# A change to a kernel

A Trainium2 kernel in raw Bass. Each change is traced through the code before it is run; then its result is given, and at the end why.

## The inputs

From the reference program:

~~~python
D_MODEL = 1024
BATCH = 1
SEQ = 256
DEPTH = 1
DEC_BATCH = 8
DEC_SEQ = 16
PAST_LEN = 512
CHUNK = 64
D_CONV_A = D_MODEL
D_CONV_B = D_MODEL
K_A = 3
K_B = 31
N_GROUPS = 4
EXPERTS_PER_GROUP = 8
N_EXPERTS = N_GROUPS * EXPERTS_PER_GROUP
TOP_K_IN_GROUP = 2
D_EXPERT = D_MODEL // 2
RMS_EPS = 1e-6
LN_EPS = 1e-5
SPLITS = (D_CONV_A, 2 * D_CONV_A, 3 * D_CONV_A, 3 * D_CONV_A + D_CONV_B, 3 * D_CONV_A + 2 * D_CONV_B)
IN_COLS = 3 * D_CONV_A + 2 * D_CONV_B + 2 * D_MODEL
kernel_name = "hybrid_shortconv_conformer_hmoe_stream_step"
_drawn_inputs = setup_inputs
def setup_inputs(seed: int = 0) -> dict:
    key = jax.random.key(seed)
    ks = jax.random.split(key, 32)
    f32 = jnp.float32
    nrm = lambda k, shape, s: jax.random.normal(k, shape, f32) * s
    L = DEPTH
    return {
        "x_prompt": nrm(ks[0], (BATCH, SEQ, D_MODEL), 1.0),
        "x_sample": nrm(ks[1], (DEC_BATCH, DEC_SEQ, D_MODEL), 1.0),
        "cache_conv_a": nrm(ks[2], (L, DEC_BATCH, K_A - 1, D_CONV_A), 1.0),
        "cache_conv_b": nrm(ks[3], (L, DEC_BATCH, K_B - 1, D_CONV_B), 1.0),
        "norm1_g": 1.0 + nrm(ks[4], (L, D_MODEL), 0.02),
        "w_in": nrm(ks[5], (L, D_MODEL, IN_COLS), D_MODEL ** -0.5),
        "gate_b": nrm(ks[6], (L, 2 * D_MODEL), 0.02),
        "conv_a_w": nrm(ks[7], (L, K_A, D_CONV_A), K_A ** -0.5),
        "w_out_a": nrm(ks[8], (L, D_CONV_A, D_MODEL), D_CONV_A ** -0.5),
        "conv_b_w": nrm(ks[9], (L, K_B, D_CONV_B), K_B ** -0.5),
        "conv_b_b": nrm(ks[10], (L, D_CONV_B), 0.02),
        "ln_b_g": 1.0 + nrm(ks[11], (L, D_CONV_B), 0.02),
        "ln_b_b": nrm(ks[12], (L, D_CONV_B), 0.02),
        "w_out_b": nrm(ks[13], (L, D_CONV_B, D_MODEL), D_CONV_B ** -0.5),
        "b_out_b": nrm(ks[14], (L, D_MODEL), 0.02),
        "w_o": nrm(ks[15], (L, D_MODEL, D_MODEL), D_MODEL ** -0.5),
        "norm2_g": 1.0 + nrm(ks[16], (L, D_MODEL), 0.02),
        "router_group_w": nrm(ks[17], (L, D_MODEL, N_GROUPS), D_MODEL ** -0.5),
        "router_group_b": nrm(ks[18], (L, N_GROUPS), 0.01),
        "router_expert_w": nrm(ks[19], (L, D_MODEL, N_EXPERTS), D_MODEL ** -0.5),
        "router_expert_b": nrm(ks[20], (L, N_EXPERTS), 0.01),
        "exp_w_gate": nrm(ks[21], (L, N_EXPERTS, D_MODEL, D_EXPERT), D_MODEL ** -0.5),
        "exp_w_up": nrm(ks[22], (L, N_EXPERTS, D_MODEL, D_EXPERT), D_MODEL ** -0.5),
        "exp_w_down": nrm(ks[23], (L, N_EXPERTS, D_EXPERT, D_MODEL), D_EXPERT ** -0.5),
        "final_norm_g": 1.0 + nrm(ks[24], (D_MODEL,), 0.02),
    }
def setup_inputs(seed=0):
    import zlib
    import numpy as np
    out = dict(_drawn_inputs(seed))
    spreads = {}
    factors = {'gate_b': 4.36,
     'ln_b_g': 10.735,
     'ln_b_b': 4.188,
     'b_out_b': 3.543,
     'router_group_b': 14.795,
     'router_expert_b': 11.376,
     'final_norm_g': 8.146,
     'norm2_g': 2.94}
    for name, (base, spread) in spreads.items():
        noise = np.random.default_rng([zlib.crc32(name.encode()), seed]).standard_normal(out[name].shape)
        drawn = base * np.exp(spread * noise) if base else spread * noise
        out[name] = __import__('jax').numpy.asarray(drawn.astype(out[name].dtype))
    for name, factor in factors.items():
        out[name] = (out[name] * factor).astype(out[name].dtype)
    return out
~~~

## The kernel

This version passes the check below. Parts that the changes do not touch are left out, as marked.

~~~python
from contextlib import ExitStack
import concourse.bass as bass
from concourse import mybir
F32 = mybir.dt.float32
F32R = mybir.dt.float32r
I32 = mybir.dt.int32
U32 = mybir.dt.uint32
BF16 = mybir.dt.bfloat16
ALU = mybir.AluOpType
ACT = mybir.ActivationFunctionType
AX = mybir.AxisListType
P = 128
def trunk_program(nc, x_prompt, x_sample, cache_a, cache_b, norm1_g, w_in, gate_b, conv_a_w, w_out_a, conv_b_w,
                  conv_b_b, ln_b_g, ln_b_b, w_out_b, b_out_b, w_o, norm2_g, group_w, group_b, expert_w, expert_b,
                  w_gate, w_up, w_down, final_g, y_prompt, y_sample, new_a_prompt, new_a_sample, new_b_prompt,
                  new_b_sample):
    D = x_prompt.shape[2]
    NP = x_prompt.shape[1]
    NS, TS = x_sample.shape[0], x_sample.shape[1]
    N = NP + NS * TS
    NT = N // P
    KB = D // P
    KA_TAPS, KB_TAPS = conv_a_w.shape[1], conv_b_w.shape[1]
    HA, HB = KA_TAPS - 1, KB_TAPS - 1
    NE, DE = w_gate.shape[1], w_gate.shape[3]
    NG = group_w.shape[2]
    EPG = NE // NG
    HK = DE // P
    T = 64
    TQ = T // 2
    QE = DE // 2
    HALF = 512
    RING = 6
    MAX_ITEMS = NE + 2 * N // T
    R = NG + NE
    BIG = 1.0e30
    PA = HA + NP
    SA = HA + TS
    PB, SB = HB + NP, HB + TS
    WA, WB = PA + NS * SA, PB + NS * SB
    SECTION = {"B": 0, "C": 1, "H": 2, "GA": 3, "GB": 4, "gA": 5, "gB": 6}
    CHUNKS = [("GB", 0), ("GA", 0), ("GB", 1), ("GA", 1), ("C", 0), ("H", 0), ("C", 1), ("H", 1), ("B", 0),
              ("B", 1), ("Wa", 0), ("Wa", 1), ("gA", 0), ("gA", 1), ("gB", 0), ("gB", 1), ("Wb", 0), ("Wb", 1),
              ("Wo", 0), ("Wo", 1)]
    NCH = len(CHUNKS)
    GROUPS = []
# ... lines 47 to 49 left out
    UNITS = 2 * NCH
    UK = KB // 2
    NW = 3
    BY_ACT = ("GB", "C", "Wa", "gA", "gB")
    CHUNK_END = [1 + max(i for i, x in enumerate(GROUPS) if x[2] == q) for q in range(NCH)]
    NBANK = 4
    def group(s, m):
        return [i for i, x in enumerate(GROUPS) if x[0] == s and x[1] == m][0]
    AUX = [("vec", 0, "dve")]
# ... lines 59 to 61 left out
    OUT_TILES = ["ap", "as", "bp", "bs0", "bs1"]
    AUX += [("new", j, "act") for j in range(2 * len(OUT_TILES))]
    AUX += [("mean", 0, "dve"), ("var", 0, "dve")]
    AUX += [("x2T", j, "act" if j % 2 else "dve") for j in range(2 * NT)]
    AUX += [("logit", i, "dve") for i in range(NT)]
    AUX += [("pos", 0, "dve"), ("table", 0, "dve"), ("quarters", 0, "dve")]
    AUX += [("spread", j, "act") for j in range(4)]
    HEAD = 6
    PRODUCTS = {q: [] for q in range(NCH)}
# ... lines 71 to 77 left out
    NPS = 4
    SLICES = {2: 4, 3: 5, 4: 4, 5: 5, 6: 4, 7: 5, 8: 4, 9: 5, 10: 5, 11: 5, 12: 5, 13: 5}
    MEAN_AT, VAR_AT, NEW_AT = 13, 14, 9
    def aux(name, j=0):
        return AUX.index([a for a in AUX if a[0] == name and a[1] == j][0])
    V_N1, V_GATE, V_CA, V_CB = 0, 1, 3, 3 + KA_TAPS
    V_CBB = V_CB + KB_TAPS
    V_LNG, V_LNB, V_BO, V_N2 = V_CBB + 1, V_CBB + 2, V_CBB + 3, V_CBB + 4
    NV = V_N2 + 1
    with ExitStack() as ctx:
        def sb(name, shape, dt=F32):
            return ctx.enter_context(nc.sbuf_tensor(name, shape, dt))
        def sem(name):
            return ctx.enter_context(nc.semaphore(name))
        bank = [ctx.enter_context(nc.psum_tensor(f"bank{i}", [P, 512], F32)) for i in range(8)]
# ... lines 93 to 96 left out
        def at(name, shape, dt, offset):
            return nc.alloc_sbuf_tensor_at(name, shape, dt, offset=offset)
        UNIT = 4 * UK * HALF
        ACTS = 4 * KB * N
# ... lines 101 to 110 left out
        cva_lo = at("cva_lo", [P, KB, N], F32R, same_at + ACTS)
        cvb = at("cvb", [P, KB, N], F32, same_at + 2 * ACTS)
        cvb_lo = at("cvb_lo", [P, KB, N], F32R, same_at + 2 * ACTS)
        n_tok = at("n_tok", [P, NT, D], F32, same_at + 3 * ACTS)
# ... lines 115 to 120 left out
        ua = sb("ua", [P, KB * WA])
# ... lines 122 to 129 left out
        ident = sb("ident", [P, P])
        ones = sb("ones", [P, P])
        ones_b = sb("ones_b", [P, P], BF16)
        before_b = sb("before_b", [P, P], BF16)
# ... lines 134 to 147 left out
        def ua_new(m, tap):
            s = ua_k[:, m, PA:WA].rearrange("p (s n) -> p s n", s=NS)
            return ua_k[:, m, tap:tap + NP], s[:, :, tap:tap + TS]
        def ub_new(m, tap):
            s = ub_k[:, m, PB:WB].rearrange("p (s n) -> p s n", s=NS)
            return ub_k[:, m, tap:tap + NP], s[:, :, tap:tap + TS]
        def both(t):
            return t[:, 0:NP], t[:, NP:N].rearrange("p (s n) -> p s n", s=NS)
        sq = ua[:, 0:KB * N].rearrange("p (k n) -> p k n", k=KB)
        gf = ub[:, D:2 * D]
        junk = ub[:, 2 * D:3 * D]
        rw = ub[:, 3 * D:3 * D + KB * R].rearrange("p (k r) -> p k r", k=KB)
        ua_b, cva_b = ua[:, :].bitcast(BF16), cva[:, :, :].rearrange("p k n -> p (k n)").bitcast(BF16)
        parts = [x.rearrange("p (i d) -> p i d", d=D) for x in
                 (ua_b[:, 0:NT * D], ua_b[:, NT * D:2 * NT * D], cva_b[:, 0:NT * D])]
        pick = cvb[:, 0, 0:NT * T // 2].bitcast(BF16).rearrange("p (i t) -> p i t", i=NT)
        xe = cvb[:, 1:3, :].rearrange("p k n -> p (k n)")[:, 0:KB * T].rearrange("p (k t) -> p k t", k=KB)
        sig = cvb[:, 3:5, :].rearrange("p k n -> p (k n)")[T:2 * T, 0:DE]
        hid = cvb[:, 5:7, :].rearrange("p k n -> p (k n)")[0:T, 0:DE]
        hidT = cvb[:, 7, 0:HK * T].rearrange("p (k t) -> p k t", k=HK)
        diagonal = x2T[:, 0:4, :]
        spread_rows = x2T[:, 4:8, :]
        at_slot = cva[:, 5:7, :]
        rt = tmp[:, :, :].rearrange("p k n -> p (k n)")
        cols = [0]
        def scratch(n, rows=P):
            a = rt[0:rows, cols[0]:cols[0] + n]
            cols[0] += n
            return a
        x_in = sem("x_in")
        vec_in = sem("vec_in")
        cache_in = sem("cache_in")
        rw_in = sem("rw_in")
        rw_scaled = sem("rw_scaled")
        rstd_ready = sem("rstd_ready")
        g_in = sem("g_in")
        unit_in = [sem(f"unit_in{i}") for i in range(NW)]
        hi_ready = sem("hi_ready")
        lo_ready = sem("lo_ready")
        half_done = sem("half_done")
        x_hi_ready = sem("x_hi_ready")
        conv_first = sem("conv_first")
        product_ready = sem("product_ready")
        product_added = sem("product_added")
        in_hi_ready = sem("in_hi_ready")
        in_lo_ready = sem("in_lo_ready")
        v_done = sem("v_done")
        added = sem("added")
        merged_hi_ready = sem("merged_hi_ready")
        merged_lo_ready = sem("merged_lo_ready")
        weights_in = [[sem(f"weights_in{i}_{h}") for h in range(2)] for i in range(RING)]
        consts = sem("consts")
        zero_ready = sem("zero_ready")
        hist_zero = sem("hist_zero")
        ssq_ready = sem("ssq_ready")
        root_in = sem("root_in")
        root_out = sem("root_out")
        normed = sem("normed")
        grp_done = sem("grp_done")
        act_grp = sem("act_grp")
        dve_grp = sem("dve_grp")
        aux_done = sem("aux_done")
        act_aux = sem("act_aux")
        dve_aux = sem("dve_aux")
        conv_b_ops = sem("conv_b_ops")
        conv_a_ops = sem("conv_a_ops")
        dve_chain = sem("dve_chain")
        centred = sem("centred")
        squared = sem("squared")
        scaled = sem("scaled")
        gate_a_merged = sem("gate_a_merged")
        stage_out = [sem(f"stage_out{i}") for i in range(2)]
        tails_ready = sem("tails_ready")
        masks_ready = sem("masks_ready")
        exp_in = sem("exp_in")
        exp_out = sem("exp_out")
        counts_ready = sem("counts_ready")
        tables_ready = sem("tables_ready")
        picked = sem("picked")
        pick_half = sem("pick_half")
        rem_ready = sem("rem_ready")
        gathered = sem("gathered")
        xe_ready = sem("xe_ready")
        gate_up_clear = sem("gate_up_clear")
        gate_up_half = sem("gate_up_half")
        gate_up_done = sem("gate_up_done")
        hid_turned = sem("hid_turned")
        hidT_ready = sem("hidT_ready")
        part_ready = [sem(f"part{i}_ready") for i in range(3)]
        rest_ready = sem("rest_ready")
        sig_ready = sem("sig_ready")
        hid_ready = sem("hid_ready")
        down_half = sem("down_half")
        down_done = sem("down_done")
        y_ready = sem("y_ready")
        slots_ready = sem("slots_ready")
        coefs_ready = sem("coefs_ready")
        diagonal_ready = sem("diagonal_ready")
        own_slot_ready = sem("own_slot_ready")
        back_part = sem("back_part")
        coef_half = sem("coef_half")
        slot_coef_ready = sem("slot_coef_ready")
        y_hi_ready = sem("y_hi_ready")
        back_ready = sem("back_ready")
        combined = sem("combined")
        tile_added = sem("tile_added")
        y_out = sem("y_out")
        def wait_group_read(eng, g):
            by_act = GROUPS[g][0] in BY_ACT
            n = sum((x[0] in BY_ACT) == by_act for x in GROUPS[:g + 1])
            eng.wait_ge(act_grp if by_act else dve_grp, n)
        def wait_aux_read(eng, a):
            n = sum(x[2] == AUX[a][2] for x in AUX[:a + 1])
            eng.wait_ge(act_aux if AUX[a][2] == "act" else dve_aux, n)
        def wait_unit_used(eng, u):
            if u % 2:
                eng.wait_ge(grp_done, CHUNK_END[u // 2])
            else:
                eng.wait_ge(half_done, u // 2 + 1)
        def product_number(kind, m, tap):
            order = [x for q in range(NCH) for x in PRODUCTS[q]]
            return order.index((kind, m, tap)) + 1
# ... lines 270 to 275 left out
        def wide(slot):
            return ring[slot][:, :].rearrange("p (k c) -> p k c", k=KB)
        def deep(slot):
            return ring[slot][:, :].rearrange("p (k c) -> p k c", k=HK)
# ... lines 280 to 303 left out
        OUT_ROWS = [HA, NS * HA, HB, NS // 2 * HB, NS // 2 * HB]
        nbs = new_b_sample.rearrange("l s h d -> (l s h) d")
        OUT_DST = [new_a_prompt.rearrange("l b h d -> (l b h) d"), new_a_sample.rearrange("l s h d -> (l s h) d"),
                   new_b_prompt.rearrange("l b h d -> (l b h) d"), nbs[0:NS // 2 * HB, :], nbs[NS // 2 * HB:, :]]
        OWN_FIRST = 3 + P // TQ
        PRODUCT_COUNT = sum(len(x) for x in PRODUCTS.values())
        CONV_B_OPS = KB * (2 * KB_TAPS - HEAD)
        ACT_AUX_NEW = sum(x[2] == "act" for x in AUX[:aux("mean")])
        WO_LAST = [[i for i, x in enumerate(GROUPS) if x == ("Wo", t, NCH - 1)][0] for t in range(NT)]
        XE = bank[0][:, 0:KB * T]
        HT = bank[2][:, 0:HK * T]
        Y = bank[3]
        def gate_and_up(second):
            return bank[1 + second][:, second * QE:(second + 1) * QE]
        def back(t):
            return bank[4 + 2 * (t % 2)], bank[5 + 2 * (t % 2)]
        block = ctx.enter_context(nc.Block())
        @block.sync
        def _(sp):
# ... lines 323 to 332 left out
            def expert_weights(e, par, first):
                for c, h in ((0, 0), (1, 0), (0, 1), (1, 1), (2, 0), (2, 1)):
# ... lines 335 to 345 left out
                    sp.dma_start(dst[:, blocks, :], src[e, :, blocks, :] if first else
                                 src[bass.ds(e, 1), :, blocks, :].rearrange("e p k c -> p (e k) c"))\
                      .then_inc(weights_in[slot][h], 16)
            expert_weights(0, 0, True)
            expert_weights(1, 1, True)
            sp.wait_ge(tables_ready, 3)
            with sp.Fori(1, NE // 2) as pair:
# ... lines 353 to 356 left out
        def _(pool):
            pool.memset(zero[:], 0.0).then_inc(zero_ready, 1)
            pool.memset(ident[:], 0.0).then_inc(consts, 1)
            pool.memset(ones[:], 1.0).then_inc(consts, 1)
            pool.memset(ones_b[:], 1.0).then_inc(consts, 1)
            pool.wait_ge(consts, 3)
            pool.iota(own_slot[:], pattern=[[0, 3]], base=0, channel_multiplier=1,
                      allow_small_or_imprecise_dtypes=True).then_inc(consts, 1)
            pool.affine_select(out=ident[:], in_=ident[:], pattern=[[1, P]], compare_op=ALU.not_equal, fill=1.0,
                               base=0, channel_multiplier=-1).then_inc(consts, 1)
            pool.affine_select(out=before_b[:], in_=ones_b[:], pattern=[[1, P]], compare_op=ALU.is_gt, fill=0.0,
                               base=0, channel_multiplier=-1).then_inc(consts, 1)
            pool.iota(iota[:], pattern=[[1, T]], base=0, channel_multiplier=0,
                      allow_small_or_imprecise_dtypes=True).then_inc(consts, 1)
            pool.iota(down_rank, pattern=[[-1, NE]], base=NE, channel_multiplier=0,
                      allow_small_or_imprecise_dtypes=True).then_inc(consts, 1)
            pool.iota(pairs_before.rearrange("a (p s) -> a p s", s=2), pattern=[[1, NE // 2 + 1], [1, 2]], base=0,
                      channel_multiplier=0, allow_small_or_imprecise_dtypes=True).then_inc(consts, 1)
            pool.iota(steps[:], pattern=[[TQ, N // TQ - 1]], base=TQ, channel_multiplier=0,
                      allow_small_or_imprecise_dtypes=True).then_inc(consts, 1)
            pool.wait_ge(consts, 10)
            for dst, src in ((table_sums[:, 0:NE], ident[0:NE, 0:NE]),
                             (table_sums[:, NE:2 * NE], before_b[0:NE, 0:NE]),
                             (table_sums[:, 2 * NE:], ones[0:NE, 0:1])):
                pool.tensor_copy(dst, src).then_inc(consts, 1)
            pool.memset(ua_k[:, :, 0:HA], 0.0).then_inc(hist_zero, 1)
            pool.memset(ub_k[:, :, 0:HB], 0.0).then_inc(hist_zero, 1)
            def low_part(u):
                pool.wait_ge(hi_ready, u + 1)
                if u >= NW:
                    wait_unit_used(pool, u - NW)
                pool.tensor_tensor(w_lo[u % NW][:, :, :], raw[u % NW][:, :, :], w_hi[u % NW][:, :, :].bitcast(F32),
                                   ALU.subtract).then_inc(lo_ready, 1)
            low_part(0)
            low_part(1)
            for q, (s, half) in enumerate(CHUNKS):
# ... lines 393 to 395 left out
                for n, (kind, m, tap) in enumerate(todo):
# ... lines 397 to 400 left out
                    if tap > 1:
                        pool.wait_ge(product_added, product_number(kind, m, tap - 1))
                    cv = (cva if kind == "a" else cvb)[:, m, :]
                    pool.tensor_tensor(cv, cv, product[:, (at_n - 1) % NPS, :], ALU.add).then_inc(product_added, 1)
                if q == VAR_AT + 1:
                    for m in range(KB):
                        pool.wait_ge(in_hi_ready, KB + m + 1)
                        pool.tensor_tensor(cvb_lo[:, m, :], cvb[:, m, :], in_hi[:, m, :].bitcast(F32), ALU.subtract)\
                            .then_inc(in_lo_ready, 1)
                if 2 * q + 3 < UNITS and not todo:
# ... lines 411 to 439 left out
        def _(act):
            def load_root_table(n):
                act.activation(zero[:, n:n + 1], zero[:, 0:1], ACT.Sqrt)
# ... lines 443 to 455 left out
            def read_aux(a):
# ... lines 457 to 459 left out
                b = bank[4 + a % 4]
                act.wait_ge(aux_done, a + 1)
                if name == "cb":
                    t, mh = j // 2, j % 2
# ... lines 464 to 487 left out
            def high_part(u):
                act.wait_ge(unit_in[u % NW], 16 * (u // NW + 1))
                if u >= NW:
                    wait_unit_used(act, u - NW)
                act.activation(w_hi[u % NW][:, :, :], raw[u % NW][:, :, :], ACT.Copy).then_inc(hi_ready, 1)
            high_part(0)
            act.wait_ge(dve_aux, 1)
            for k in range(KB):
                a = aux("xT", k)
                act.wait_ge(aux_done, a + 1)
                act.activation(x_hi[:, k, :], bank[4 + a % 4][:, 0:N], ACT.Copy, scale=vec[:, k, V_N1:V_N1 + 1])\
                   .then_inc(x_hi_ready, 1)
# ... lines 500 to 505 left out
            def form_product(kind, m, tap):
                n = product_number(kind, m, tap)
                if n > NPS:
                    act.wait_ge(product_added, n - NPS)
                src, v = (ua_new, V_CA) if kind == "a" else (ub_new, V_CB)
                for x, y in zip(src(m, tap), both(product[:, (n - 1) % NPS, :])):
                    last = act.activation(y, x, ACT.Copy, scale=vec[:, m, v + tap:v + tap + 1])
                last.then_inc(product_ready, 1)
            def high_in(m, src):
                act.activation(in_hi[:, m, :], src, ACT.Copy).then_inc(in_hi_ready, 1)
            for q, (s, half) in enumerate(CHUNKS):
# ... lines 517 to 547 left out
                if q == VAR_AT:
                    for k in range(KB):
                        act.wait_ge(centred, k + 1)
                        act.activation(sq[:, k, :], cvb[:, k, :], ACT.Square).then_inc(squared, 1)
                if q == VAR_AT + 1:
                    act.wait_ge(root_in, 2)
                    act.activation(sq[:, 0, :], sq[:, 1, :], ACT.Sqrt).then_inc(root_out, 1)
                    for k in range(KB):
                        act.wait_ge(scaled, k + 1)
# ... lines 557 to 561 left out
                for g in [i for i, x in enumerate(GROUPS) if x[2] == q]:
                    m = GROUPS[g][1]
                    if q == NEW_AT and m == KB - 1:
                        act.wait_ge(product_added, PRODUCT_COUNT)
                        for a in range(aux("new", 0), aux("mean")):
                            read_aux(a)
                    b = bank[g % NBANK][:, 0:N]
# ... lines 569 to 577 left out
                    elif s == "Wa":
                        if m == 0:
                            act.wait_ge(aux_done, aux("mean"))
                        act.activation(merged[:, m, :], b, ACT.Copy).then_inc(act_grp, 1)
                    elif s == "gA":
# ... lines 583 to 597 left out
                if q == 1:
                    for a in range(aux("ca"), aux("new", 0)):
                        read_aux(a)
            act.wait_ge(conv_b_ops, CONV_B_OPS)
            act.wait_ge(act_aux, ACT_AUX_NEW)
            act.dma_start(gf, final_g.rearrange("(a d) -> a d", a=1).to_broadcast([P, D])).then_inc(g_in, 16)
# ... lines 604 to 628 left out
            def put_on_diagonals(j, column):
                for i in range(NT):
                    act.activation(diagonal[:, j, i * P:(i + 1) * P], ident[:, :], ACT.Copy, scale=column[:, i:i + 1])\
                       .then_inc(diagonal_ready, 1)
# ... lines 633 to 687 left out
        def _(dve):
            chain = [0]
            def link(ins):
                chain[0] += 1
                ins.then_inc(dve_chain, 1)
                dve.wait_ge(dve_chain, chain[0])
            def rms_scale(n_ssq, n_root, src, mid, root, inv):
                dve.wait_ge(ssq_ready, n_ssq)
                dve.tensor_scalar(mid, src, 1.0 / D, 1e-6, ALU.mult, ALU.add).then_inc(root_in, 1)
                dve.wait_ge(root_out, n_root)
                link(dve.reciprocal(inv, root))
            dve.wait_ge(x_in, 32)
            dve.scalar_tensor_tensor(cva[:, :, :].rearrange("p k n -> p (k n)")[:, (NT - 1) * D:NT * D],
# ... lines 701 to 706 left out
            def read_aux(a):
# ... lines 708 to 710 left out
                b = bank[4 + a % 4]
                dve.wait_ge(aux_done, a + 1)
                if name == "vec":
                    dve.tensor_copy(vec[:, :, :].rearrange("p k v -> p (k v)"), b[:, 0:KB * NV]).then_inc(dve_aux, 1)
# ... lines 715 to 736 left out
            for g in range(P // TQ):
                own = own_slot[g * TQ:(g + 1) * TQ, 2:3]
                first_of = TQ if g < 2 else 0
                dve.tensor_scalar(own, own, float(first_of - g * TQ), None, ALU.add).then_inc(own_slot_ready, 1)
            conv_b_at = {}
            ops = [0]
            def conv_b(half, tap):
                for m in range(4 * half, 4 * half + 4):
                    w = vec[:, m, V_CB + tap:V_CB + tap + 1]
                    if half == 1 and tap == HEAD:
                        dve.wait_ge(product_added, product_number("b", m, HEAD - 1))
                    for part, (src, dst) in enumerate(zip(ub_new(m, tap), both(cvb[:, m, :]))):
                        if tap == 0:
                            ins = dve.tensor_scalar(dst, src, w, vec[:, m, V_CBB:V_CBB + 1], ALU.mult, ALU.add)
                        else:
                            if (m, part) in conv_b_at:
                                dve.wait_ge(conv_b_ops, conv_b_at[m, part])
                            ins = dve.scalar_tensor_tensor(dst, src, w, dst, ALU.mult, ALU.add)
                        ins.then_inc(conv_b_ops, 1)
                        ops[0] += 1
                        conv_b_at[m, part] = ops[0]
            def read_group(g):
                s, m, q = GROUPS[g]
                dve.wait_ge(grp_done, g + 1)
                b = bank[g % NBANK]
                if s == "GA":
                    wait_group_read(dve, group("GB", m))
                    for src, t, dst in zip(both(b[:, 0:N]), both(tmp[:, m % 4, :]), ub_new(m, HB)):
                        last = dve.tensor_tensor(dst, src, t, ALU.mult)
                    last.then_inc(dve_grp, 1)
                elif s == "H":
                    wait_group_read(dve, group("C", m))
                    for src, t, dst in zip(both(b[:, 0:N]), both(tmp[:, m % 4, :]), ua_new(m, HA)):
                        last = dve.tensor_tensor(dst, src, t, ALU.mult)
                    last.then_inc(dve_grp, 1)
                elif s == "B":
                    dve.wait_ge(product_added, product_number("a", m, KA_TAPS - 1))
                    dve.tensor_tensor(cva[:, m, :], b[:, 0:N], cva[:, m, :], ALU.mult).then_inc(dve_grp, 1)
                elif s == "Wb":
                    wait_group_read(dve, group("gB", m))
                    dve.wait_ge(gate_a_merged, m + 1)
                    dve.scalar_tensor_tensor(cva[:, m, :], b[:, 0:N], vec[:, m, V_BO:V_BO + 1], cva[:, m, :],
                                             ALU.add, ALU.mult).then_inc(dve_grp, 1)
                    wait_group_read(dve, g)
                    dve.tensor_tensor(merged[:, m, :], merged[:, m, :], cva[:, m, :], ALU.add).then_inc(added, 1)
                else:
                    half = q - (NCH - 2)
                    xs = x_tok[:, m, half * 512:(half + 1) * 512]
                    dve.tensor_tensor(xs, b[:, :], xs, ALU.add).then_inc(dve_grp, 1)
            taps = [(0, k) for k in range(KB_TAPS)] + [(1, k) for k in range(HEAD, KB_TAPS)]
            for q, (s, half) in enumerate(CHUNKS):
                groups = [i for i, x in enumerate(GROUPS) if x[2] == q]
                n_slices = SLICES.get(q, 0)
                for _ in range(min(2, n_slices)):
                    conv_b(*taps.pop(0))
                for j, g in enumerate(groups):
                    if s not in BY_ACT:
                        read_group(g)
                    if 2 + j < n_slices:
                        conv_b(*taps.pop(0))
                if q in (1, 3):
                    wait_group_read(dve, groups[-1])
                if q == 1:
                    read_aux(aux("ca"))
                    dve.wait_ge(hist_zero, 2)
                    for j in range(4):
                        wait_aux_read(dve, aux("cb", j))
                    wait_aux_read(dve, aux("ca"))
                if q == MEAN_AT:
                    assert not taps
                    a = aux("mean")
                    dve.wait_ge(aux_done, a + 1)
                    for k in range(KB):
                        last = dve.scalar_tensor_tensor(cvb[:, k, :], bank[4 + a % 4][:, 0:N], -1.0 / D, cvb[:, k, :],
                                                        ALU.mult, ALU.add)
                        last.then_inc(centred, 1)
                    dve.wait_ge(centred, KB)
                    dve.tensor_copy(small[:, 40:41], small[:, 12:13]).then_inc(dve_aux, 1)
                if q == VAR_AT:
                    a = aux("var")
                    dve.wait_ge(aux_done, a + 1)
                    dve.tensor_scalar(sq[:, 1, :], bank[4 + a % 4][:, 0:N], 1.0 / D, 1e-5, ALU.mult, ALU.add)\
                       .then_inc(dve_aux, 1)
                    wait_aux_read(dve, a)
                    dve.tensor_copy(small[:, 41:42], small[:, 12:13]).then_inc(root_in, 1)
                    dve.wait_ge(root_out, 2)
                    link(dve.reciprocal(sq[:, 2, :], sq[:, 0, :]))
                    for k in range(KB):
                        dve.tensor_tensor(cvb[:, k, :], cvb[:, k, :], sq[:, 2, :], ALU.mult).then_inc(scaled, 1)
            dve.wait_ge(rw_in, 64)
            link(dve.tensor_tensor(rw, rw, vec[:, :, V_N2:V_N2 + 1].to_broadcast([P, KB, R]), ALU.mult))
            dve.tensor_copy(small[:, 37:38], small[:, 12:13]).then_inc(rw_scaled, 1)
            for i in range(NT):
                read_aux(aux("x2T", 2 * i))
            dve.wait_ge(ssq_ready, 2 * NT)
            dve.tensor_scalar(small[:, 4:4 + NT], small[:, 0:NT], 1.0 / D, 1e-6, ALU.mult, ALU.add).then_inc(root_in, 1)
            dve.wait_ge(root_out, 3)
            dve.reciprocal(small[:, 32:32 + NT], small[:, 8:8 + NT]).then_inc(rstd_ready, 1)
            dve.wait_ge(rstd_ready, 1)
            for i in range(NT):
                a = aux("logit", i)
                dve.wait_ge(aux_done, a + 1)
                dve.scalar_tensor_tensor(lg[:, i, :], bank[4 + a % 4][:, 0:R], small[:, 32 + i:33 + i], rbias,
                                         ALU.mult, ALU.add).then_inc(dve_aux, 1)
            wait_aux_read(dve, aux("logit", NT - 1))
            def spread(col, n):
                return col.unsqueeze(2).to_broadcast([P, NT, n])
            def first_max(values, n, best, hot_out, ta):
                link(dve.tensor_reduce(best, values, AX.X, ALU.max))
                link(dve.tensor_tensor(ta, values, spread(best, n), ALU.is_equal))
                link(dve.tensor_tensor(ta, ta, down_rank[:, 0:n].unsqueeze(1).to_broadcast([P, NT, n]), ALU.mult))
                link(dve.tensor_reduce(psum_g, ta, AX.X, ALU.max))
                link(dve.tensor_tensor(hot_out, ta, spread(psum_g, n), ALU.is_equal))
            dve.wait_ge(consts, 13)
            first_max(lg[:, :, 0:NG], NG, gmax, ghot, t0[:, :, 0:NG])
            gpen = t1[:, :, 0:NG]
            link(dve.tensor_scalar(gpen, ghot, BIG, -BIG, ALU.mult, ALU.add))
            link(dve.tensor_tensor(le.rearrange("p i (g e) -> p i g e", g=NG),
                                   lg[:, :, NG:R].rearrange("p i (g e) -> p i g e", g=NG),
                                   gpen.unsqueeze(3).to_broadcast([P, NT, NG, EPG]), ALU.add))
            first_max(le, NE, top[0], hot[0], t0)
            link(dve.scalar_tensor_tensor(le, hot[0], -BIG, le, ALU.mult, ALU.add))
            first_max(le, NE, top[1], hot[1], t0)
            dve.tensor_tensor(both_b, hot[0], hot[1], ALU.add).then_inc(masks_ready, 1)
            dve.tensor_tensor(gexp, lg[:, :, 0:NG], spread(gmax, NG), ALU.subtract).then_inc(exp_in, 1)
            dve.tensor_tensor(dexp, top[1], top[0], ALU.subtract).then_inc(exp_in, 1)
            a = aux("pos")
            b = bank[4 + a % 4]
            dve.wait_ge(aux_done, a + 1)
            link(dve.tensor_copy(cnt, b[0:NE, NT * NE:NT * NE + 1]))
            link(dve.tensor_scalar(more_each, steps[:], cnt, None, ALU.is_lt))
            every_second = more_each[:, 1:N // TQ - 1].rearrange("e (n two) -> e n two", two=2)[:, :, 0]
            link(dve.tensor_reduce(more, every_second, AX.X, ALU.add))
            dve.tensor_scalar(ntile_b, ones[0:NE, :], more, 1.0, ALU.mult, ALU.add).then_inc(counts_ready, 1)
            dve.tensor_copy(t0, b[:, 0:NT * NE].rearrange("p (i e) -> p i e", i=NT)).then_inc(dve_aux, 1)
            a = aux("table")
            b = bank[4 + a % 4]
            dve.wait_ge(aux_done, a + 1)
            wait_aux_read(dve, aux("pos"))
            link(dve.scalar_tensor_tensor(t0, b[:, NE:2 * NE].unsqueeze(1).to_broadcast([P, NT, NE]), float(T), t0,
                                          ALU.mult, ALU.add))
            link(dve.tensor_tensor(hot_slots, hots, t0.unsqueeze(1).to_broadcast([P, 2, NT, NE]), ALU.mult))
            link(dve.tensor_reduce(slot_rem, hot_slots, AX.X, ALU.add))
            dve.tensor_copy(slot_f, slot_rem).then_inc(slots_ready, 1)
            dve.wait_ge(slots_ready, 1)
            def pick_tokens(pick_base, pick_n):
                for i in range(NT):
                    dve.tensor_scalar(pick[:, i, :], iota[:, :], slot_rem[:, 0, i:i + 1], None, ALU.is_equal)\
                       .then_inc(pick_half, 1)
                for i in range(NT):
                    dve.wait_ge(pick_half, pick_base + i + 1)
                    last = dve.scalar_tensor_tensor(pick[:, i, :], iota[:, :], slot_rem[:, 1, i:i + 1],
                                                    pick[:, i, :], ALU.is_equal, ALU.add)
                last.then_inc(picked, 1)
                dve.wait_ge(picked, pick_n + 1)
                dve.tensor_scalar(slot_rem, slot_rem, -float(T), None, ALU.add).then_inc(rem_ready, 1)
                dve.wait_ge(rem_ready, pick_n + 1)
            def take_gathered(n):
                dve.wait_ge(gathered, n)
                dve.tensor_tensor(xe, XE.rearrange("p (k t) -> p k t", k=KB),
                                  vec[:, :, V_N2:V_N2 + 1].to_broadcast([P, KB, T]), ALU.mult).then_inc(xe_ready, 1)
            pick_tokens(0, 0)
            link(dve.tensor_reduce(more, more_each, AX.X, ALU.add))
            dve.tensor_scalar(quarters_b, ones[0:NE, :], more, 1.0, ALU.mult, ALU.add).then_inc(counts_ready, 1)
            dve.wait_ge(part_ready[1], NT)
            dve.tensor_tensor(parts[2][:, NT - 1, :], n_tok[:, NT - 1, :], parts[1][:, NT - 1, :], ALU.subtract)\
# ... lines 903 to 907 left out
            a_q = aux("quarters")
            dve.wait_ge(aux_done, a_q + 1)
            dve.tensor_copy(table[:, 3 * NE + 2:], bank[4 + a_q % 4][0:1, 0:NE]).then_inc(tables_ready, 1)
            dve.wait_ge(tables_ready, 3)
            dve.tensor_copy(small[:, 36:37], small[:, 12:13]).then_inc(dve_aux, 1)
            dve.tensor_copy(small[:, 38:39], small[:, 12:13]).then_inc(dve_aux, 1)
            dve.wait_ge(exp_out, 2)
            link(dve.tensor_reduce(psum_g, gexp, AX.X, ALU.add))
            link(dve.tensor_scalar(coef[1], dexp, 1.0, None, ALU.add))
            link(dve.tensor_tensor(coef[1], coef[1], psum_g, ALU.mult))
            link(dve.reciprocal(coef[0], coef[1]))
            dve.tensor_tensor(coef[1], dexp, coef[0], ALU.mult).then_inc(coefs_ready, 1)
            def add_rows(c):
                for t in range(NT):
                    dve.wait_ge(combined, c * NT + t + 1)
                    dve.wait_ge(tile_added, c * NT + t + 1)
                    for h in range(2):
                        xs = x_tok[:, t, h * HALF:(h + 1) * HALF]
                        last = dve.tensor_tensor(xs, back(t)[h][:, :], xs, ALU.add)
                    last.then_inc(tile_added, 1)
            def next_coefficients(n):
                for c in range(2):
                    dve.scalar_tensor_tensor(at_slot[:, c, :], spread_rows[:, c, :], own_slot[:, 2:3],
                                             spread_rows[:, 2 + c, :], ALU.is_equal, ALU.mult,
                                             accum_out=coef_part[:, c:c + 1]).then_inc(coef_half, 1)
                dve.wait_ge(coef_half, n * 2 + 2)
                for second, found in enumerate((slice(T, P), slice(0, T))):
                    dve.tensor_tensor(slot_coef[T:P, second:second + 1], coef_part[found, 0:1],
                                      coef_part[found, 1:2], ALU.add).then_inc(slot_coef_ready, 1)
# ... lines 937 to 993 left out
            def mean_square(i):
                dve.wait_ge(ssq_ready, 2 * NT + i + 1)
                dve.tensor_scalar(small[:, 20 + i:21 + i], small[:, 16 + i:17 + i], 1.0 / D, 1e-6, ALU.mult, ALU.add)\
                   .then_inc(root_in, 1)
            dve.wait_ge(g_in, 16)
            mean_square(0)
            for i in range(NT):
                dve.wait_ge(root_out, 4 + i)
                link(dve.reciprocal(small[:, 28 + i:29 + i], small[:, 24 + i:25 + i]))
                if i < NT - 1:
                    mean_square(i + 1)
# ... lines 1005 to 1007 left out
        def _(pe):
            def start_aux(a):
                if a >= 4:
                    wait_aux_read(pe, a - 4)
                return bank[4 + a % 4]
            def end_aux(ins):
                ins.then_inc(aux_done, 1)
            pe.wait_ge(consts, 13)
            pe.wait_ge(vec_in, 16 * 9)
            b = start_aux(aux("vec"))
            for m in range(KB):
                last = pe.transpose(b[:, m * NV:(m + 1) * NV], stage[0:NV, 0, m * P:(m + 1) * P], ident[0:NV, 0:NV])
            end_aux(last)
            for k in range(KB):
                b = start_aux(aux("xT", k))
                for i in range(NT):
                    pe.wait_ge(normed, i + 1)
                    last = pe.transpose(b[:, i * P:(i + 1) * P], n_tok[:, i, k * P:(k + 1) * P], ident[:, :])
                end_aux(last)
            def cached_rows():
                pe.wait_ge(cache_in, 32)
                b = start_aux(aux("ca"))
                n = NS * HA
                for m in range(KB):
                    last = pe.transpose(b[:, m * n:(m + 1) * n], stage[0:n, 1, m * P:(m + 1) * P], ident[0:n, 0:n])
                end_aux(last)
                n = NS // 2 * HB
                cache_rows = cvb[:, :, :].rearrange("p k n -> p (k n)")[:, 0:2 * D].rearrange("p (t d) -> p t d", t=2)
                for j in range(4):
                    b = start_aux(aux("cb", j))
                    for m in range(4):
                        c0 = (4 * (j % 2) + m) * P
                        last = pe.transpose(b[:, m * n:(m + 1) * n], cache_rows[0:n, j // 2, c0:c0 + P], ident[0:n, 0:n])
                    end_aux(last)
            def new_rows(t, m):
                if t == 0:
                    return ua_k[:, m, PA - HA:PA]
                if t == 1:
                    return tails[:, m, 0:NS * HA]
                if t == 2:
                    return ub_k[:, m, PB - HB:PB]
                n = NS // 2 * HB
                return tails[:, m, NS * HA + (t - 3) * n:NS * HA + (t - 2) * n]
            def split_products(b, cols, w, x, k, first, last_of_group, weights_move):
                for n, (wp, xp) in enumerate(((w[0], x[0]), (w[0], x[1]), (w[1], x[0]))):
                    start, stop = first and n == 0, last_of_group and n == 2
                    if weights_move:
                        ins = pe.matmul(b, xp[:, k, cols], wp[:, k % UK, :], start=start, stop=stop)
                    else:
                        ins = pe.matmul(b, wp[:, k % UK, cols], xp[:, k, :], start=start, stop=stop)
                return ins
            for q, (s, half) in enumerate(CHUNKS):
                groups = [i for i, x in enumerate(GROUPS) if x[2] == q]
                for h in range(2):
                    u = 2 * q + h
                    pe.wait_ge(lo_ready, u + 1)
                    ready = {"Wa": (in_lo_ready, UK * (h + 1)), "Wb": (in_lo_ready, KB + UK * (h + 1)),
                             "Wo": (merged_lo_ready, UK * (h + 1))}.get(s)
                    if ready:
                        pe.wait_ge(*ready)
                    x = {"Wa": (in_hi, cva_lo), "Wb": (in_hi, cvb_lo), "Wo": (x_hi, merged_lo)}.get(s, (x_hi, x_lo))
                    for j, g in enumerate(groups):
                        if h == 0 and g >= NBANK:
                            wait_group_read(pe, g - NBANK)
                        b = bank[g % NBANK]
                        for kk in range(UK):
                            k = h * UK + kk
                            if u == 0 and j == 0:
                                wait_aux_read(pe, aux("xT", k))
                            if u == 1 and j == 0:
                                wait_aux_read(pe, aux("xT", k))
                            last = split_products(b[:, :] if s == "Wo" else b[:, 0:N], slice(j * P, (j + 1) * P),
                                                  (w_hi[u % NW], w_lo[u % NW]), x, k, k == 0, k == KB - 1, s == "Wo")
                        if h == 1:
                            last.then_inc(grp_done, 1)
                    if h == 0:
                        last.then_inc(half_done, 1)
                if q == 1:
                    cached_rows()
                if q == NEW_AT:
                    pe.wait_ge(tails_ready, 2 * KB)
                    for a in range(aux("new", 0), aux("mean")):
                        t, h = AUX[a][1] // 2, AUX[a][1] % 2
                        b = start_aux(a)
                        for m4 in range(4):
                            last = pe.transpose(b[0:OUT_ROWS[t], m4 * P:(m4 + 1) * P], new_rows(t, 4 * h + m4),
                                                ident[:, :])
                        end_aux(last)
                if q == MEAN_AT:
                    pe.wait_ge(conv_b_ops, CONV_B_OPS)
                    b = start_aux(aux("mean"))
                    for k in range(KB):
                        last = pe.matmul(b[:, 0:N], ones[:, :], cvb[:, k, :], start=(k == 0), stop=(k == KB - 1))
                    end_aux(last)
                if q == VAR_AT:
                    pe.wait_ge(squared, KB)
                    b = start_aux(aux("var"))
                    for k in range(KB):
                        last = pe.matmul(b[:, 0:N], ones[:, :], sq[:, k, :], start=(k == 0), stop=(k == KB - 1))
                    end_aux(last)
            for a in range(aux("x2T", 0), aux("logit", 0)):
                t, h = AUX[a][1] // 2, AUX[a][1] % 2
                b = start_aux(a)
                wait_group_read(pe, WO_LAST[t])
                for k in range(4):
                    last = pe.transpose(b[:, k * P:(k + 1) * P], x_tok[:, t, (4 * h + k) * P:(4 * h + k + 1) * P],
                                        ident[:, :])
                end_aux(last)
            pe.wait_ge(rw_scaled, 1)
            for i in range(NT):
                b = start_aux(aux("logit", i))
                for h in range(2):
                    wait_aux_read(pe, aux("x2T", 2 * i + h))
                for k in range(KB):
                    last = pe.matmul(b[:, 0:R], x2T[:, k, i * P:(i + 1) * P], rw[:, k, :],
                                     start=(k == 0), stop=(k == KB - 1))
                end_aux(last)
            pe.wait_ge(masks_ready, 1)
            b = start_aux(aux("pos"))
            for i in range(NT):
                for j in range(i + 1):
                    pe.matmul(b[:, i * NE:(i + 1) * NE], before_b[:, :] if j == i else ones_b[:, :], both_b[:, j, :],
                              start=(j == 0), stop=(j == i))
            for j in range(NT):
                last = pe.matmul(b[0:NE, NT * NE:NT * NE + 1], both_b[:, j, :], ones_b[:, 0:1],
                                 start=(j == 0), stop=(j == NT - 1))
            end_aux(last)
            pe.wait_ge(counts_ready, 1)
            b = start_aux(aux("table"))
            end_aux(pe.matmul(b[:, 0:2 * NE + 1], ntile_b, table_sums[:, :], start=True, stop=True))
            pe.wait_ge(counts_ready, 2)
            b = start_aux(aux("quarters"))
            end_aux(pe.matmul(b[:, 0:NE], quarters_b, table_sums[:, 0:NE], start=True, stop=True))
            def gather(blocks):
                for k in blocks:
                    for c in range(3):
                        for i in range(NT):
                            last = pe.matmul(XE[:, k * T:(k + 1) * T], parts[c][:, i, k * P:(k + 1) * P],
                                             pick[:, i, :], start=(c == 0 and i == 0), stop=(c == 2 and i == NT - 1))
                if KB - 1 in blocks:
                    last.then_inc(gathered, 1)
            def spread(j):
                pe.wait_ge(diagonal_ready, (j + 1) * NT)
                b = start_aux(aux("spread", j))
                end_aux(pe.matmul(b[:, 0:N], ones[:, :], diagonal[:, j, :], start=True, stop=True))
            spread(0)
            spread(1)
            pe.wait_ge(picked, 1)
            for part in part_ready:
                pe.wait_ge(part, NT)
            wait_group_read(pe, len(GROUPS) - 1)
            gather(range(KB))
# ... lines 1160 to 1165 left out
            def combine(t, c):
                pe.wait_ge(tile_added, c * NT + (NT, NT - 1, NT + 1)[t])
                for h, b in enumerate(back(t)):
                    for part, y in enumerate((y_hi, y_lo)):
                        last = pe.matmul(b[:, :], back_to[:, t * P:(t + 1) * P], y[:, h * HALF:(h + 1) * HALF],
                                         start=(part == 0), stop=(part == 1))
                last.then_inc(combined, 1)
            def gate_up(part, slots, second):
                for k in range(part * KB // 2, (part + 1) * KB // 2):
                    for q in range(4):
                        last = pe.matmul(gate_and_up(second)[q * TQ:(q + 1) * TQ, :],
                                         xe[:, k, second * TQ:(second + 1) * TQ],
                                         wide(slots[q // 2])[:, k, q % 2 * QE:(q % 2 + 1) * QE],
                                         start=(k == 0), stop=(k == KB - 1))
                return last
            def item(i, slots, filled, c, second_slots):
                pe.wait_ge(xe_ready, i + 1)
                for part, done in enumerate((gate_up_half, gate_up_done)):
                    pe.wait_ge(weights_in[slots[0]][part], filled)
                    pe.wait_ge(weights_in[slots[1]][part], filled)
                    with pe.If(second_slots):
                        gate_up(part, slots, 1)
                    gate_up(part, slots, 0).then_inc(done, 1)
                pe.wait_ge(y_ready, i + 2)
                if c is not None:
# ... lines 1191 to 1208 left out
                pe.wait_ge(hidT_ready, i + 1)
                for part, done in enumerate((down_half, down_done)):
                    pe.wait_ge(weights_in[slots[2]][part], filled)
                    for k in range(part * HK // 2, (part + 1) * HK // 2):
                        for h in range(2):
                            last = pe.matmul(Y[h * T:(h + 1) * T, :], hidT[:, k, :],
# ... lines 1215 to 1238 left out
_INS = ["x_prompt", "x_sample", "cache_conv_a", "cache_conv_b", "norm1_g", "w_in", "gate_b", "conv_a_w", "w_out_a",
# ... lines 1240 to 1242 left out
def kernel(**inputs):
# ... lines 1244 to 1248 left out
    for name in _INS:
        a = np.ascontiguousarray(inputs[name])
        arrays[f"in_{name}"] = a
        args.append(nc.dram_tensor(f"in_{name}", a.shape, mybir.dt.from_np(a.dtype), kind="ExternalInput").ap())
    xp, xs, ca, cb = (inputs[n].shape for n in _INS[:4])
    outs = [xp, xs, (ca[0], xp[0]) + tuple(ca[2:]), ca, (cb[0], xp[0]) + tuple(cb[2:]), cb]
    for i, shape in enumerate(outs):
        args.append(nc.dram_tensor(f"out_{i}", tuple(shape), F32, kind="ExternalOutput").ap())
# ... lines 1257 to 1260 left out
~~~

## The check

Each version is built for the chip and then run in the instruction-level simulator with its race detector on. The run must end, and the outputs must be finite and agree with the reference within bounds. A version can fail by a data race, a semaphore race, a deadlock, NaN or inf, wrong values, a read of memory that it has not written, or a refusal by the build. The simulator fills memory that was never written with NaN and refuses most reads of bytes that still belong to an earlier tile.

## Change 1, to the kernel above

~~~diff
--- before.py
+++ after.py
@@ -214,6 +214,7 @@
         dve_chain = sem("dve_chain")
         centred = sem("centred")
         squared = sem("squared")
+        blocks_summed = sem("blocks_summed")
         scaled = sem("scaled")
         gate_a_merged = sem("gate_a_merged")
         stage_out = [sem(f"stage_out{i}") for i in range(2)]
@@ -804,6 +805,14 @@
                     wait_aux_read(dve, aux("ca"))
                 if q == MEAN_AT:
                     assert not taps
+                    for m, part in ((m, part) for m in range(KB) for part in range(2)):
+                        dve.wait_ge(conv_b_ops, conv_b_at[m, part])
+                    link(dve.tensor_tensor(sq[:, 0, :], cvb[:, 0, :], cvb[:, 1, :], ALU.add))
+                    for k in range(2, KB):
+                        last = dve.tensor_tensor(sq[:, 0, :], sq[:, 0, :], cvb[:, k, :], ALU.add)
+                        if k < KB - 1:
+                            link(last)
+                    last.then_inc(blocks_summed, 1)
                     a = aux("mean")
                     dve.wait_ge(aux_done, a + 1)
                     for k in range(KB):
@@ -813,6 +822,13 @@
                     dve.wait_ge(centred, KB)
                     dve.tensor_copy(small[:, 40:41], small[:, 12:13]).then_inc(dve_aux, 1)
                 if q == VAR_AT:
+                    dve.wait_ge(squared, 1)
+                    for k in range(1, KB):
+                        dve.wait_ge(squared, k + 1)
+                        last = dve.tensor_tensor(sq[:, 0, :], sq[:, 0, :], sq[:, k, :], ALU.add)
+                        if k < KB - 1:
+                            link(last)
+                    last.then_inc(blocks_summed, 1)
                     a = aux("var")
                     dve.wait_ge(aux_done, a + 1)
                     dve.tensor_scalar(sq[:, 1, :], bank[4 + a % 4][:, 0:N], 1.0 / D, 1e-5, ALU.mult, ALU.add)\
@@ -1094,17 +1110,11 @@
                                                 ident[:, :])
                         end_aux(last)
                 if q == MEAN_AT:
-                    pe.wait_ge(conv_b_ops, CONV_B_OPS)
-                    b = start_aux(aux("mean"))
-                    for k in range(KB):
-                        last = pe.matmul(b[:, 0:N], ones[:, :], cvb[:, k, :], start=(k == 0), stop=(k == KB - 1))
-                    end_aux(last)
+                    pe.wait_ge(blocks_summed, 1)
+                    end_aux(pe.matmul(start_aux(aux("mean"))[:, 0:N], ones[:, :], sq[:, 0, :], start=True, stop=True))
                 if q == VAR_AT:
-                    pe.wait_ge(squared, KB)
-                    b = start_aux(aux("var"))
-                    for k in range(KB):
-                        last = pe.matmul(b[:, 0:N], ones[:, :], sq[:, k, :], start=(k == 0), stop=(k == KB - 1))
-                    end_aux(last)
+                    pe.wait_ge(blocks_summed, 2)
+                    end_aux(pe.matmul(start_aux(aux("var"))[:, 0:N], ones[:, :], sq[:, 0, :], start=True, stop=True))
             for a in range(aux("x2T", 0), aux("logit", 0)):
                 t, h = AUX[a][1] // 2, AUX[a][1] % 2
                 b = start_aux(a)
~~~

### Trace

1. The diff, hunk by hunk.
   - Hunk 1 adds the semaphore `blocks_summed`.
   - Hunk 2 (DVE, `MEAN_AT`) adds waits on `conv_b_ops`, seven adds of the eight `cvb` blocks into `sq[:, 0, :]`, and one increment of `blocks_summed`, all before the wait for the mean.
   - Hunk 3 (DVE, `VAR_AT`) adds waits on `squared`, seven adds of `sq` blocks into `sq[:, 0, :]`, and a second increment.
   - Hunk 4 (PE) replaces each eight-matmul sum by one matmul of `ones` with `sq[:, 0, :]`, waiting `blocks_summed` 1 and 2. The waits `conv_b_ops >= CONV_B_OPS` and `squared >= KB` leave PE.

2. Sizes. N = 256 + 8*16 = 384, NT = 3, KB = 8. HA = 2, so PA = 258, SA = 18, WA = 258 + 144 = 402. `sq = ua[:, 0:KB * N]`, so `sq[:, 0, :]` is columns 0..383 of `ua`. `ua` block m=0 occupies columns 0..401. The new sum therefore lands on block 0 of conv A's history and input, including its prompt tail at columns 256..257.

3. Are the `conv_b_ops` waits complete? `taps` covers half 0 with 31 taps and half 1 with taps 6..30, so `conv_b_at` holds all 16 keys (m, part). The last trip, m=7 part 1, waits for ops = 8*(62-6) = 448 = `CONV_B_OPS`. The earlier keys wait for smaller values. All 448 increments come from DVE, so the first add reads finished `cvb` blocks. Pool's additions to half 1 were already waited for at `if half == 1 and tap == HEAD`.

4. Is the chain of adds ordered within DVE? The first add is linked. k=2..6 are linked, each waiting before the next reads `sq[:, 0, :]`. k=7 carries `blocks_summed` instead. PE waits for 1, so it reads the finished sum. DVE then waits for `aux_done` of the mean before it centres `cvb`, which also orders k=7's read of `cvb[:, 7, :]` before the overwrite. The read-after-write rule of the Trainium skill's VectorE page, that the pipeline flush does not make such a pair safe, is met here.

5. Variance part. ACT's `Square` writes `sq[:, 0, :]` after `centred >= 1`. That increment follows DVE's wait for the mean matmul, so PE's read of the old sum is over. DVE waits `squared` 1, then 2 before k=1, up to 8 before k=7. k=1..6 are linked and k=7 increments `blocks_summed` to 2. DVE's write of `sq[:, 1, :]` comes after `aux_done`, and its reader k=1 was linked. No trip is out of order.

6. Arithmetic. Multiplying by `ones` sums over the 128 partitions. The blocks were summed beforehand, so the total over 1024 channels is the same. Only the rounding order changes. Operands are float32 in SBUF, and the output is 384 columns, within one 2 KiB bank. A single matmul with `start=True, stop=True` is a whole group.

7. Could it hang? DVE reaches the sum with no wait on PE's mean. PE then waits for `blocks_summed`, which has one increment per phase, both by DVE. ACT's squares need `centred`, which needs the mean. There is no cycle.

8. Who else still uses `ua` block 0 when the early write happens? Before the change `sq` was first written by ACT at `VAR_AT` behind `centred`, hence behind PE's mean matmul. Now DVE writes it ahead of that. The known readers are:
   - ACT's `form_product("a", 0, tap)`, which reads `ua_new(0, tap)`;
   - PE at `NEW_AT` = 9, where `new_rows(0, 0)` returns `ua_k[:, 0, PA - HA:PA]`, columns 256..257;
   - the writer of `tails`, whose lines are left out, so nothing is claimed about it.

9. ACT's products. At q=8, DVE's `read_group` for ("B", 0) waits `product_added` up to ("a", 0, 2). Pool adds a product only once it is formed, though its exact wait is in left-out lines. This reader appears ordered before DVE's sum.

10. PE's transposes. On PE they follow chunk 9's groups: `pe.wait_ge(tails_ready, 2 * KB)`, then `start_aux`, then four transposes for t=0, h=0, with `end_aux` incrementing `aux_done`. An edge to DVE would need DVE to wait on something PE signals at or after that point. DVE's waits from there are as follows.
   - q=9, s="B": `grp_done` up to chunk 9's last group, which PE signals before the transposes.
   - q=10, 11 (Wa) and q=12, 13 (gA): all are in `BY_ACT`, so `read_group` is skipped. Only `conv_b` runs, five slices each.
   - `conv_b`: waits on `conv_b_ops`, DVE's own, and once per block of half 1 on `product_added`.
   - q=13: `conv_b_ops` again, then the write of `sq[:, 0, :]`.
   The wait `aux_done >= a + 1` for the mean stands after the seven adds.

11. Can `product_added` carry the edge indirectly through Pool or ACT? ACT waits `product_added >= PRODUCT_COUNT` before its first `read_aux` of the "new" group. PE's fifth "new" transpose group waits, through `start_aux`, for ACT's read of the first. So every product is added before PE can leave the "new" block. Only ACT's `read_aux` consumes the first "new" group, and that comes after the count. No product's increment can depend on these transposes having finished, so the edge is absent.

12. Does the removed PE wait matter? It ordered PE's mean matmul after DVE's operations, not DVE after PE. The old safety came from the write of `sq` sitting behind `centred`. The engines are independent and synchronise only through semaphores, as the Trainium skill's overview states. DVE's own `conv_b` work takes time, but the time elapsed is not an order.

13. Weighing. The sums, counts, matmul forms and chains hold. The fault is a write-after-read on `ua` columns 256..257: DVE's first add at `MEAN_AT` against PE's transpose of conv A's prompt tail at `NEW_AT`. No printed semaphore orders them, and DVE's loop is printed in full over that stretch. If DVE ran ahead, `new_a_prompt` would be corrupted. On the usual timing the values would be right, so a race report is the first failure expected, ahead of wrong values.

Verdict before the run: it fails with a data race (chance of passing: 8 in 100).

### Result

The version failed with a data race.

~~~text
RaceCondition: Single-core race (core 0)
WRITE(ua) without proper synchronization with prior op READ(ua) which is Activation instruction #178, but this WRITE is only synchronized with Activation instructions through #177.
Prior Instruction I-905 : ACT Activation wait:S[dve_grp]>=16 out=[dt.float32@n_tok_72_set:[[3072, 128], [1, 16]]] in=[dt.float32@ua_set+274:[[3216, 128], [18, 8], [1, 2]], 0, 1, 0] func=ActivationFunctionType.Copy  update:S[tails_ready]++1
Current Instruction I-2468 : DVE TensorTensor wait:S[conv_b_ops]>=448 out=[dt.float32@ua_set:[[3216, 128], [1, 384]]] in=[dt.float32@cvb_70_set:[[3072, 128], [1, 384]], dt.float32@cvb_70_set+384:[[3072, 128], [1, 384]]] op=AluOpType.add  update:S[dve_chain]++1
~~~

## Trying a fix

The message names ACT's I-905, a read of ua from column 274 that increments tails_ready, against DVE's I-2468, the first add, which writes columns 0..383. PA + SA - HA = 258 + 18 - 2 = 274, with step 18 over 8 streams: block 0's sample tails, partly inside the sum's target. DVE's add waits for conv_b_ops >= 448, which DVE alone raises, and DVE's earlier waits reach only Activation #177, so ACT's copy, #178, is unordered. The line that set it off is the new write of sq[:, 0, :] ahead of the mean's aux_done wait. Step 8 left this reader open; steps 10 and 13 found the same missing edge for PE's transpose of columns 256..257. A repair must cover both. PE waits for tails_ready >= 2 * KB before all "new" transposes, so DVE's wait for aux_done >= aux("mean") covers both, where tails_ready would cover only ACT.

~~~diff
--- before.py
+++ after.py
@@ -806,4 +806,5 @@
                 if q == MEAN_AT:
                     assert not taps
+                    dve.wait_ge(aux_done, aux("mean"))
                     for m, part in ((m, part) for m in range(KB) for part in range(2)):
                         dve.wait_ge(conv_b_ops, conv_b_at[m, part])
~~~

The wait counts every aux group before the mean, so all "new" transposes, and the ACT copies they waited for, precede the first add. PE reaches that count without needing blocks_summed, and DVE has by then issued all 448 conv B operations, so no cycle appears. The mean's own increment follows this wait through blocks_summed. The remaining risk is a left-out reader of ua or a fault in the variance part that the first report hid; both look unlikely. Chance of passing: 92 in 100.

The patched version passed the check.

The run confirms that the patched version passes, its variance part included; it was not run on a chip. The patch cures the fault. It waits for more than this write needs: `sq[:, 0, :]` lies within block 0, whose prompt tail is read in the first "new" group, so `aux("new", 0) + 1` would do. It gives up overlap of the sum with the later transposes. The early sum stays.

## Why change 1 failed

The deciding rule is the Trainium skill's overview: the engines run in parallel and are ordered only through semaphores. In the kernel before the change, ACT's `Square` was the first write of `sq`. It sat behind `centred`, and so behind the mean matmul, which PE issues after the "new" transposes. A chip has the same unordered overwrite, and a late ACT or PE would read sums; that corruption is not run.

The trace in hindsight. The forecast was right. Steps 8 and 10 decided it, and their conclusions hold: the early write of `sq[:, 0, :]`, and DVE's waits from `NEW_AT` to `MEAN_AT`, none of which covers the two reads of tails in `ua` block 0. Step 10's list is incomplete: at q=9 `read_group` also waits on `product_added` for each "B" group. Step 11 deals with that semaphore, so the conclusion stands. The pair that the trace named is PE's transpose; the message names ACT's copy of the sample tails, whose lines are left out and about which step 8 rightly claimed nothing. The missing order is the same, and the patched version's wait covers both. Step 9 rested partly on left-out lines of Pool. The result settles that the tail copy reads `ua` on ACT. The recounts of 448, 258 and 402 hold.

To carry over. When a scratch view of a live buffer gets an earlier first write, on the same engine or another, list every reader of the underlying columns on all engines and find what orders each one before the new write, directly or through a chain of waits.
